# A change to a kernel

A Trainium2 kernel in raw Bass. Each change is traced through the code before it is run; then its result is given, and at the end why.

## The inputs

From the reference program:

~~~python
D_MODEL = 1024
BATCH = 1
SEQ = 512
DEPTH = 1
HEAD_DIM = 64
N_FOX_HEADS = 8
N_SB_HEADS = 8
FOX_WIDTH = N_FOX_HEADS * HEAD_DIM
SB_WIDTH = N_SB_HEADS * HEAD_DIM
N_GROUPS = 4
EXPERTS_PER_GROUP = 4
N_EXPERTS = N_GROUPS * EXPERTS_PER_GROUP
TOP_K_EXPERTS = 2
D_FF_EXPERT = D_MODEL // 2
Q_BLOCK = 128
RMS_EPS = 1e-6
N_MOD = 6
IN_SPLITS = (
    FOX_WIDTH, 2 * FOX_WIDTH, 3 * FOX_WIDTH,
    3 * FOX_WIDTH + N_FOX_HEADS,
    3 * FOX_WIDTH + N_FOX_HEADS + SB_WIDTH,
    3 * FOX_WIDTH + N_FOX_HEADS + 2 * SB_WIDTH,
    3 * FOX_WIDTH + N_FOX_HEADS + 3 * SB_WIDTH,
    3 * FOX_WIDTH + N_FOX_HEADS + 3 * SB_WIDTH + D_MODEL,
)
N_IN = 3 * FOX_WIDTH + N_FOX_HEADS + 3 * SB_WIDTH + 2 * D_MODEL
DEPTH_2 = 2
N_A_LAYERS = (DEPTH_2 + 1) // 2
N_C_LAYERS = DEPTH_2 // 2
D_FF = 4 * D_MODEL
EPS = 1e-6
NEG = -1e30
CONV_WIDTH = D_MODEL // 2
CONV_GROUPS = 8
CONV_K = 3
MLA_HEADS = 8
MLA_NOPE = 64
MLA_ROPE = 32
MLA_V = 64
MLA_KV_RANK = 256
ROPE_THETA = 10000.0
def setup_inputs(seed=0):
    out = dict(first_inputs(seed))
    for name, value in second_inputs(seed + 1).items():
        if name != "x":
            out[name + "_2"] = value
    return out
def setup_inputs(seed=0):
    import zlib
    import numpy as np
    out = dict(_drawn_inputs(seed))
    spreads = {}
    factors = {'norm1_g': 5.952,
     'b_forget': 6.237,
     'norm2_g': 3.916,
     'router_group_b': 7.004,
     'router_expert_b': 8.0,
     'a_q_norm_2': 8.0,
     'a_kv_norm_2': 5.044,
     'c_cmp_pe_k_2': 8.0}
    for name, (base, spread) in spreads.items():
        noise = np.random.default_rng([zlib.crc32(name.encode()), seed]).standard_normal(out[name].shape)
        drawn = base * np.exp(spread * noise) if base else spread * noise
        out[name] = jnp.asarray(drawn.astype(out[name].dtype))
    for name, factor in factors.items():
        out[name] = (out[name] * factor).astype(out[name].dtype)
    return out
~~~

## The kernel

This version passes the check below. Parts that the changes do not touch are left out, as marked.

~~~python
import numpy as np
import concourse.bass as bass
from concourse import mybir
F32 = mybir.dt.float32
F32R = mybir.dt.float32r
BF16 = mybir.dt.bfloat16
I32 = mybir.dt.int32
ALU = mybir.AluOpType
ACT = mybir.ActivationFunctionType
AX = mybir.AxisListType
P = 128
D = 1024
T = 512
NT = T // P
ND = D // P
W = 512
KK = 4
# ... lines 18 to 22 left out
DH = 64
NH1 = 8
# ... lines 25 to 30 left out
NSA_H, NSA_G, NSA_R = 16, 4, 4
# ... lines 32 to 36 left out
VEC_AT = {}
# ... lines 38 to 41 left out
NVEC = _n
SW_FA, SW_KR, SW_GT, SW_RG, SW_RE, SW_N = 0, 8, 40, 88, 92, 108
CH = {}
# ... lines 45 to 48 left out
    CH[_name] = _n
    _n += _rows
GR = {}
# ... lines 52 to 55 left out
    GR[_name] = _n
# ... lines 57 to 122 left out
def program(nc, a, out):
    def sb(name, shape, dt=F32):
        return nc.alloc_sbuf_tensor(name, shape, dt)
    def sem(name):
        return nc.alloc_semaphore(name)
# ... lines 128 to 141 left out
    BIG = sb("BIG", [P, 16384])
    nat_at = nc.sbuf_base
    NAT = sb("NAT", [P, NT, D])
    IDENT = sb("IDENT", [P, P])
    IDB = sb("IDB", [P, P], BF16)
    CMB = sb("CMB", [P, P], BF16)
    SMB = sb("SMB", [P, P], BF16)
# ... lines 149 to 151 left out
    SW = sb("SW", [P, ND, SW_N])
    ROW = sb("ROW", [P, D])
    COLS = sb("COLS", [P, NVEC])
    MCOLS = sb("MCOLS", [P, 48])
    GS = sb("GS", [P, 2, ND])
    COS = sb("COS", [P, NT, 16])
    SIN = sb("SIN", [P, NT, 16])
    score_at = nc.sbuf_base
    SCORE = sb("SCORE", [P, 4, T])
    pt_at = nc.sbuf_base
    PT = sb("PT", [P, 2, NT, P])
    QS = sb("QS", [P, 2, T])
    STAT = sb("STAT", [P, 64])
    PB = [nc.alloc_psum_tensor(f"PB{i}", [P, T], F32) for i in range(8)]
# ... lines 166 to 173 left out
    mod_dram = nc.dram_tensor("mod_scratch", (1, 6 * D), F32).ap()
# ... lines 175 to 181 left out
    acc_done = sem("acc_done")
    acc_free = [sem(f"acc_free{s}") for s in range(2)]
# ... lines 184 to 187 left out
    def wait_apart(eng, s, value):
        eng.wait_ge(s, value)
        eng.sem_inc(waited, 1)
    def part_no(stage, part, turn=0, per_turn=0):
        return SPLIT[stage] + part + turn * per_turn
    def tall(w, k0, c0, kk=KK, width=W):
        return w[k0 * P:(k0 + kk) * P, c0:c0 + width].rearrange("(t p) n -> p t n", p=P)
    def slot_count(n, turn=0, per_turn=0):
        return 16 * (n // SLOTS + 1) + turn * (16 * per_turn // SLOTS)
    def slot(n, kk=KK, width=W):
        if kk == KK and width == W:
            return RING[:, n % SLOTS]
        return RING[:, n % SLOTS].rearrange("p a b -> p (a b)")[:, 0:kk * width].rearrange("p (a b) -> p a b", a=kk)
    high_ready, low_ready = sem("high_parts_written"), sem("low_parts_written")
# ... lines 202 to 207 stand in the diff
    bank_done = sem("bank_complete")
    n_xn, n_tp, aux_in = sem("rows_normed"), sem("norm_transposed"), sem("later_loads")
    n_ht = [sem(f"HT_written{m}") for m in range(2)]
    row_in = sem("gain_row_loaded")
    x_rows = sem("X_rows_updated")
    fg_dve, fg_act = sem("forget_vector"), sem("forget_scalar")
    f_rows_in, f_pads = sem("forget_rows_in"), sem("pads_cleared")
    heads_high, heads_low = sem("head_operands_high"), sem("head_operands_low")
# ... lines 216 to 257 left out
    TMPB = BIG[:, 12 * D + 2 * P:12 * D + 3 * P]
    BF = sb("BF", [NH1, 1])
    MT, SIG = big(4096, ND, T), big(8192, 8, T)
    FY, FA, FN = NAT[0:NH1, 3, 0:T], NAT[0:NH1, 3, T:D], SCORE[0:NH1, 3, :]
# ... lines 262 to 301 left out
    at = [0]
# ... lines 303 to 326 left out
    F = 4
    ADA = [big(4096 * i, ND, W) for i in range(3)]
    XN = big(8192, NT, D)
    ADA_EARLY = [SCORE[:, i, :] for i in range(2)]
    ADA_ROWS = QS[0:1, :, :]
    ADA_ACC = [NAT[:, g // 2, g % 2 * W:g % 2 * W + W] for g in range(6)]
    GATE1 = NAT[0:1, 0, :]
# ... lines 334 to 344 left out
    LATERC = over("LATERC", big_at + 15008 * F, [P, P])
# ... lines 346 to 377 left out
    FKA, FKB = over("FKA", big_at, [P, NH1, T], F32R), over("FKB", big_at + 4096 * F, [P, NH1, T], F32R)
# ... lines 379 to 381 left out
    HALFC = over("HALFC", big_at + 14592 * F, [P, 2, P])
    FLAGC = over("FLAGC", big_at + 14848 * F, [P, 2])
    FWT = over("FWT", big_at + 15360 * F, [P, 2, T], F32R)
    FV = over("FV", nat_at, [P, NT, 4, 3, DH])
# ... lines 386 to 404 left out
    MAX_NO = {t: n for n, t in enumerate(MAX_ORDER)}
    PER_HEAD = len(NSA_BLOCKS) // NSA_H
    block = nc.Block()
    with block as blk:
        @blk.sync
        def _(sp):
            def load(n, src, kk=KK, width=W, turn=0, per_turn=0):
# ... lines 412 to 414 left out
            def halves(n, w, c0, k0=0, turn=0, per_turn=0):
                load(n, tall(w, k0, c0), turn=turn, per_turn=per_turn)
                load(n + 1, tall(w, k0 + KK, c0), turn=turn, per_turn=per_turn)
            ada = a["ada_w"][0]
            def pair(i, c0):
                sp.dma_start(ADA[i], ada[:, c0:c0 + W].rearrange("(t p) n -> p t n", p=P)).then_inc(ada_in[i], 16)
            halves(0, ada, 0)
# ... lines 422 to 428 stand in the diff
            w_cols = [0, 512, 1024, 1544, 2056, 2568]
            halves(CH["qkv"], w_in, w_cols[0])
            sp.wait_ge(n_tp, ND)
            pair(2, 4 * W)
            sp.wait_ge(ada_dve, 1)
            pair(0, 5 * W)
            load(CH["qkv"] + 2, tall(w_in, 0, w_cols[1]))
            sp.wait_ge(ada_dve, 2)
            pair(1, 6 * W)
            load(CH["qkv"] + 3, tall(w_in, KK, w_cols[1]))
            load(CH["qkv"] + 4, tall(w_in, 0, w_cols[2]))
# ... lines 440 to 453 stand in the diff
                sp.wait_ge(fo_free, h + 1)
                sp.dma_start(FSUMS[h % 4:h % 4 + 1, h // 4, :], FROW[src:src + 1, h // 2 % 2, :]).then_inc(fs_in[h % 2], 16)
            pair(0, 8 * W)
            load(CH["qkv"] + 9, tall(w_in, KK, w_cols[4]))
            halves(CH["qkv"] + 10, w_in, w_cols[5])
            sp.wait_ge(ada_dve, 7)
            pair(0, 9 * W)
            for half in range(2):
                n = CH["gates"] + 6 * half
                halves(n, w_in, 3080 + half * W)
                load(n + 2, tall(a["w_branch_fox"][0], 0, half * W))
                if half == 0:
                    sp.wait_ge(zeroed, 3)
                    sp.dma_start(NAT[0:1, 0, :], a["ada_b"][:, 5 * D:6 * D]).then_inc(mod_io, 16)
                else:
                    sp.wait_ge(ada_dve, 9)
# ... lines 470 to 474 left out
            def expert(at_, w, e, k0, c0):
                n = CH["moe"] + at_
                sp.wait_ge(low_ready, part_no("wout", 2 * at_ + 2) if at_ < SLOTS else part_no("moe", 2 * (at_ - SLOTS) + 2))
                sp.dma_start(slot(n), tall(w[0, e], k0, c0)).then_inc(arrived[n % SLOTS], 16)
# ... lines 479 to 555 left out
        BCOL = VEC_AT["ada_b"]
# ... lines 557 to 566 left out
        NM, RSUM = STAT[:, 24:28], STAT[:, 28:32]
        RINV, GSC = STAT[:, 32:36], STAT[:, 36:40]
# ... lines 569 to 594 left out
        def splitter(split, stage, chunks, turn=0, parts_a_turn=0, chunks_a_turn=0):
            done = [0]
            def upto(n):
                while done[0] < min(n, 2 * len(chunks)):
                    q = done[0]
                    split(stage, q, chunks[q // 2], turn, parts_a_turn, chunks_a_turn)
                    done[0] += 1
# ... lines 602 to 620 left out
        def _(act):
            chain = [0]
            def link(ins):
                ins.then_inc(act_chain, 1)
                chain[0] += 1
                act.wait_ge(act_chain, chain[0])
# ... lines 627 to 634 left out
            act.sem_inc(exped, AHEAD)
            first(CROWS, a["c"].rearrange("a (r p) -> (a r) p", p=P))
            first(IDENT[:, :], a["k_ident"])
# ... lines 638 to 641 left out
                rest(VROWS[VEC_AT[name]:VEC_AT[name] + rows, :], src.rearrange("a (r p) -> (a r) p", p=P))
            rest(VROWS[0:8, :], a["c"].rearrange("a (r p) -> (a r) p", p=P))
            rest(TMPB, a["k_strict"])
# ... lines 645 to 665 stand in the diff
            def gate_row():
                act.wait_ge(vec_t, 4)
                for n in range(2):
                    ins = nc.scalar.copy(GATE1[:, n * W:(n + 1) * W], PB[1 + n][0:1, :])
                ins.then_inc(cact, 1)
            def stats(src, squares=NAT, fresh=False):
                for i in range(NT):
                    if fresh:
# ... lines 674 to 678 left out
                nc.scalar.activation(RMS, SS, ACT.Sqrt, bias=EPSC, scale=1.0 / D).then_inc(n_rms, NT)
# ... lines 680 to 686 left out
            def join(stage, rows_again=True):
                k = POST.index(stage)
                act.wait_ge(half_ms, k + 1)
                for i in range(NT):
# ... lines 691 to 697 left out
                    nc.scalar.activation(PRMS[:, one], SSB[:, one], ACT.Sqrt, bias=MSA[:, one], scale=1.0 / D).then_inc(p_rms, 1)
                for i in range(NT if rows_again else 0):
# ... lines 700 to 703 left out
                    nc.scalar.activation(RMS[:, one], SS[:, one], ACT.Sqrt, bias=EPSC, scale=1.0 / D).then_inc(n_rms, 1)
            row_tiles = [0]
            tps = [0]
            def affine(gain, shift):
                for d in range(0, ND, 2):
                    act.wait_ge(n_tp, tps[0] + d + 1)
                    nc.scalar.activation(HT[:, d, :], PB[d][:, :], ACT.Identity, bias=shift[:, d:d + 1],
                                         scale=gain[:, d:d + 1]).then_inc(n_ht[0], 1)
                tps[0] += ND
            def high_rows(gain, upto):
                for d in range(ND):
                    act.wait_ge(n_tp, tps[0] + d + 1)
                    nc.scalar.activation(HTH[:, d, :], PB[d][:, :], ACT.Copy, scale=gain[:, d:d + 1]).then_inc(norm_high, 1)
# ... lines 717 to 735 left out
            def attention(kind):
# ... lines 737 to 739 left out
                for it in range(turns):
                    n0 = AHEAD + u0 + it * U
                    for s in range(U + lag):
                        if s < U:
# ... lines 744 to 746 left out
                            nc.scalar.activation(sc[:, 0:nk], sc[:, 0:nk], ACT.Exp, bias=NM[:, u % 4:u % 4 + 1],
                                                 scale=-1.0, accum_out=RSUM[:, u % 4:u % 4 + 1]).then_inc(exped, 1)
# ... lines 749 to 755 left out
            for i in range(NT):
                link(nc.scalar.activation(XN[:, i, :], X[:, i, :], ACT.Square, accum_out=SS[:, i:i + 1]))
                nc.scalar.activation(RMS[:, i:i + 1], SS[:, i:i + 1], ACT.Sqrt, bias=EPSC, scale=1.0 / D).then_inc(n_rms, 1)
# ... lines 759 to 764 left out
            g = GR["qkv"]
            upto = splitter(split, "qkv", chunk_list("qkv", 12))
            upto(1)
            act.wait_ge(cols, 2)
            act.wait_ge(n_ht[0], ND)
            for d in range(ND):
                nc.scalar.activation(HTH[:, d, :], XT[:, d, :], ACT.Identity, bias=MCOLS[:, d:d + 1],
# ... lines 772 to 803 stand in the diff
                nc.scalar.copy(FQA[64:68, h % 4, :], PB[7][64:68, :]).then_inc(fm_row, 1)
            def fox_move_out(h):
# ... lines 806 to 814 left out
            for n in range(len(FOX_BLOCKS) + 2):
                if n < len(FOX_BLOCKS):
# ... lines 817 to 820 left out
                    nc.scalar.activation(PROB[:, n % 4, 0:T - j * P], PB[(0, 3, 4)[n % 3]][:, 0:T - j * P],
                                         ACT.Exp).then_inc(fp_done, 1)
# ... lines 823 to 828 left out
            for p in range(4):
                ps, even, odd = PB[p], 2 * p, 2 * p + 1
# ... lines 831 to 834 left out
                ins.then_inc(heads_high, 1)
# ... lines 836 to 839 left out
            act.wait_ge(ada_dve, 8)
            for p in range(4):
                ps, even, odd = PB[4 + p], 2 * p, 2 * p + 1
                nc.scalar.copy(SKB[0:DH, even, :], ps[0:DH, :])
                nc.scalar.copy(SKB[DH:P, odd, :], ps[DH:P, :])
                nc.scalar.copy(SKB[0:DH, odd, :], ps[DH:P, :]).then_inc(heads_high, 1)
# ... lines 846 to 859 left out
            for s_ in range(len(SB_UNITS) + 3):
                if s_ < len(SB_UNITS):
# ... lines 862 to 867 left out
                    nc.scalar.activation(SQS[:, s_ % 4, 0:nk], PB[4 + s_ % 3][:, 0:nk], ACT.Sigmoid,
                                         scale=-1.0).then_inc(sb_beta, 1)
                if s_ >= 3:
                    sb_move_probs(s_ - 3)
            act.wait_ge(mod_io, 32)
# ... lines 873 to 945 left out
            def expert(E, e):
                act.wait_ge(x_tp, AHEAD + E + 1)
                for d in range(4):
                    ins = nc.scalar.activation(XST[e % 2][:, d, :], PB[rows_banks(E)[0]][:, d * P:(d + 1) * P], ACT.Identity,
                                               bias=MCOLS[:, 24 + d:25 + d], scale=GS[:, 1, d:d + 1])
# ... lines 951 to 1076 left out
            nc.scalar.copy(SWGH[:, :, 32:48], SW[:, :, SW_GT:SW_GT + NSA_H]).then_inc(narrow_high, 1)
# ... lines 1078 to 1081 left out
            act.sem_inc(acc_free[0], 1)
# ... lines 1083 to 1091 left out
            def keys_high(b, bank):
# ... lines 1093 to 1096 left out
                for j in range(2):
                    ps, even, odd = PB[bank + j], b * NSA_G + 2 * j, b * NSA_G + 2 * j + 1
# ... lines 1099 to 1102 left out
                    nc.scalar.copy(NKB[0:DH, odd, :], ps[DH:P, :]).then_inc(k_high, 1)
# ... lines 1104 to 1108 left out
            for m in range(2):
                act.wait_ge(c_mm, 2 + m)
                nc.scalar.activation(HD[:, m, :, :].rearrange("p a b -> p (a b)"), PB[m][0:DH, 0:NSA_G * NCMP],
                                     ACT.Gelu_apprx_tanh, bias=BC[:, m:m + 1]).then_inc(c_act, 1)
# ... lines 1113 to 1135 left out
            for n in range(len(NSA_BLOCKS) + 2):
                if n < len(NSA_BLOCKS):
# ... lines 1138 to 1142 left out
                    nc.scalar.activation(PROB[0:rows, n % 4, 0:width], PB[n % 3][0:rows, 0:width], ACT.Exp).then_inc(p_done, 1)
# ... lines 1144 to 1159 left out
        def _(pool):
            chain = [0]
            def link(ins):
                ins.then_inc(pool_chain, 1)
# ... lines 1164 to 1190 stand in the diff
                link(nc.gpsimd.tensor_copy(FQA[64:68, h % 4, :], FLAGC[64:68, 0:1].broadcast_to([4, T])))
                link(nc.gpsimd.tensor_copy(FQB[DH:P, h % 4, :], src))
                high = FQA[0:DH, h % 4, :] if h % 2 == 0 else FQB[DH:P, h % 4, :]
                nc.gpsimd.tensor_tensor(FQB[0:DH, h % 4, :], src, high.bitcast(F32), ALU.subtract).then_inc(fq_ready, 1)
                pool.wait_ge(fq_ready, h + 1)
            pool.wait_ge(fs_done, len(FOX_BLOCKS))
            nc.gpsimd.memset(SQ2[DH:P, :, :].bitcast(F32), 0.0).then_inc(f_pads, 1)
            pool.wait_ge(f_pads, 9)
            pool.wait_ge(acc_done, GR["qkv"] + 8)
# ... lines 1200 to 1203 left out
            pool.wait_ge(ada_dve, 10)
# ... lines 1205 to 1253 left out
            for i in range(NT):
                kv = KVN[:, i, :].rearrange("p (h d) -> p h d", h=MLA_H)
                nc.gpsimd.tensor_copy(KN[:, i, :, 0:NOPE], kv[:, :, 0:NOPE])
                nc.gpsimd.tensor_copy(KN[:, i, :, NOPE:QK_D],
                                      KR2[:, i, :].unsqueeze(1).broadcast_to([P, MLA_H, ROPE_D])).then_inc(m_kn, 1)
# ... lines 1259 to 1280 left out
            for h in range(NSA_H):
# ... lines 1282 to 1291 left out
                nc.gpsimd.tensor_tensor(NQB[0:DH, h % 4, :], src, high.bitcast(F32), ALU.subtract).then_inc(q_ready, 1)
                pool.wait_ge(q_ready, h + 1)
        @blk.tensor
        def _(pe):
# ... lines 1296 to 1299 left out
            def await_set(g, turn=0, per_turn=0):
                pe.wait_ge(acc_free[g % 2], g // 2 + turn * (per_turn // 2))
            def group(g, c, kind, src, chunks=2, turn=0, groups_a_turn=0, chunks_a_turn=0, k_base=0,
                      k_total=None, opens=True, closes=True):
                if opens:
                    await_set(g, turn, groups_a_turn)
# ... lines 1306 to 1329 left out
            def split_group(g, stage, q0, kind, parts=4, wait_norm=None, midway=None, midway_at=2, by_bank=False):
                await_set(g)
                x = input_buffers(stage)
                for m in range(parts):
                    q = q0 + m
                    pe.wait_ge(low_ready, part_no(stage, q) + 1)
                    w = tuple(t[:, q % 2] for t in weight_buffers(stage))
                    for b in range(4):
                        for k in range(2):
                            kk = 2 * (q % 2) + k if kind == "D" else 2 * m + k
                            if wait_norm is not None and (b == 0 or m == 0 and k == 0):
                                pe.wait_ge(norm_low, wait_norm - ND + max(kk, b) + 1)
                            for n, ins in enumerate(three(PB[4 * (g % 2) + b][:, :], w, k, x, kk, kind,
                                                          slice(b * P, (b + 1) * P), m == 0 and k == 0,
                                                          m == parts - 1 and k == 1)):
                                if b == 0 and k == 0 and n == 0:
                                    ins.then_inc(part_begun, 1)
                                if b == 0 and k == 0 and n == 1 and q % 2 == 0:
                                    begin(ins, None)
                        if by_bank and m == parts - 1 and b < NT - 1:
                            ins.then_inc(bank_done, 1)
                    if midway is not None and m == midway_at:
                        midway()
                ins.then_inc(acc_done, 1)
            pe.sem_inc(acc_done, GR["mod"])
            pe.sem_inc(tp, AHEAD)
            pe.sem_inc(qk, AHEAD)
            pe.sem_inc(pv, AHEAD)
            pe.sem_inc(x_tp, AHEAD)
            def ada_rows(g):
                await_set(GR["mod"] + g)
# ... lines 1361 to 1369 left out
            def ada_columns(at, src, rows, bank=5):
                for j in range(4):
                    ins = pe.matmul(PB[bank][:, 2 * (at + j):2 * (at + j) + 2], src[:, j * P:(j + 1) * P], ONES[0:rows, 0:2],
                                    start=True, stop=True)
                return ins
            def ada_sums(groups, accs, bank):
                for n, g in enumerate(groups):
                    ins = pe.matmul(PB[bank + n][0:1, :], ONES[:, 0:1], accs[g], start=True, stop=True)
                ins.then_inc(vec_t, 1)
            pe.wait_ge(loaded, 32)
            pe.transpose(PB[7][:, 0:8], CROWS, IDENT[0:8, 0:8]).then_inc(vec_t, 1)
            pe.wait_ge(cact, 1)
            ada_rows(0)
            for d in range(ND):
                if d > 5:
                    pe.wait_ge(n_ht[0], d - 5)
                for i in range(NT):
                    if d == 0:
                        pe.wait_ge(n_xn, i + 1)
                    ins = pe.transpose(PB[XT_BANK[d]][:, i * P:(i + 1) * P], XN[:, i, d * P:(d + 1) * P], IDENT[:, :])
                ins.then_inc(n_tp, 1)
            pe.wait_ge(n_ht[0], 5)
            pe.wait_ge(loaded_rest, 16 * (len(VECS) + 2))
# ... lines 1393 to 1405 stand in the diff
                    pe.wait_ge(n_xn, rows[0] * NT + i + 1)
                    for d in range(ND):
                        ins = pe.transpose(PB[d][:, i * P:(i + 1) * P], NAT[:, i, d * P:(d + 1) * P], IDENT[:, :])
# ... lines 1409 to 1453 left out
            def heads_T(d, bank):
                pe.wait_ge(normed, AHEAD + 2 * NT * (d + 1))
                for i in range(NT):
                    ins = pe.transpose(PB[bank][:, i * P:(i + 1) * P], NAT[:, i, d * P:(d + 1) * P], IDENT[:, :])
# ... lines 1458 to 1477 stand in the diff
                if n >= 2:
                    pe.wait_ge(fm_max, n - 1)
                for i in MAX_PARTS[turn]:
                    at_ = 384 if (turn, i) == (1, 0) else 0
                    pe.matmul(bank[:, at_:at_ + (i + 1) * P], FQA[:, h % 4, i * P:(i + 1) * P],
                              FKA[:, h, 0:(i + 1) * P], start=(i == MAX_PARTS[turn][0]), stop=False, skip_group_check=True)
            def fox_max_masks(h, turn):
                n = 3 * h + turn
                bank = PB[1 + n % 2]
                for i in MAX_PARTS[turn]:
                    at_ = 384 if (turn, i) == (1, 0) else 0
                    ins = pe.matmul(bank[:, at_ + i * P:at_ + (i + 1) * P], IDB[:, :], CMB[:, :], start=False, stop=True,
                                    skip_group_check=True)
                ins.then_inc(fm_done, 1)
            def fox_max_T(h):
                pe.wait_ge(fm_max, 3 * h + 3)
                if h == 0:
                    pe.wait_ge(fg_dve, 3)
# ... lines 1496 to 1500 left out
            def fox_spread(p):
                pe.wait_ge(fw_ready, p // 2 + 1)
                if p == 0:
                    pe.wait_ge(fm_row, NH1)
# ... lines 1505 to 1527 left out
            pe.wait_ge(cact, 2)
            pe.wait_ge(cols, 3)
            pe.wait_ge(f_rows_in, 32)
            pe.wait_ge(heads_low, 1)
# ... lines 1532 to 1561 left out
            def sb_scores(u):
# ... lines 1563 to 1568 left out
                pe.matmul(dst[:, i * P:nk], IDB[:, :], SMB[:, :], start=False, stop=True).then_inc(sz_done, 1)
# ... lines 1570 to 1694 left out
            def gate_up_split(e, after):
                pe.wait_ge(x_lo, e + 1)
                for j in range(8):
                    q, bank = 8 * e + j, PB[(2, 7)[e % 2]] if j < 4 else PB[3]
# ... lines 1699 to 1859 left out
            for m in range(3, 5):
                await_set(g + m + 1)
                bank = 4 * ((g + m + 1) % 2)
# ... lines 1863 to 1901 left out
            def maxima(h, b, turn):
                n = MAX_NO[h, b, turn]
                bank, grp = PB[3 + n % 2], h // NSA_R
# ... lines 1905 to 1916 left out
            def max_masks(h, b, turn):
                bank = PB[3 + MAX_NO[h, b, turn] % 2]
# ... lines 1919 to 2025 left out
        def _(dve):
            chain = [0]
            def link(ins):
                ins.then_inc(dve_chain, 1)
                chain[0] += 1
                dve.wait_ge(dve_chain, chain[0])
            V = nc.vector
            for s in (scored, normed, ev[0], ev[1]):
                dve.sem_inc(s, AHEAD)
            for s in (acc_free[0], acc_free[1], act_done, y_ev):
                dve.sem_inc(s, 1)
            V.memset(EPS2, EPS * EPS)
            V.memset(EPSC, EPS).then_inc(consts_cast, 1)
            V.memset(ONES[:, :], 1.0)
# ... lines 2040 to 2046 stand in the diff
                        ins = V.tensor_scalar(acc, w, ck, None, ALU.mult)
                    else:
                        ins = V.scalar_tensor_tensor(out=acc, in0=w, scalar=ck, in1=acc, op0=ALU.mult, op1=ALU.add)
                    if k < ND - 1:
                        link(ins)
                    else:
                        ins.then_inc(ada_dve, 1)
# ... lines 2054 to 2078 left out
            def low_rows(gain, upto):
                for d in range(ND):
                    dve.wait_ge(norm_high, highs[0] + d + 1)
                    V.scalar_tensor_tensor(out=HTL[:, d, :], in0=PB[d][:, :], scalar=gain[:, d:d + 1], in1=HTH[:, d, :].bitcast(F32),
                                           op0=ALU.mult, op1=ALU.subtract).then_inc(norm_low, 1)
# ... lines 2084 to 2127 left out
            def attention(kind, bias, dst):
# ... lines 2129 to 2131 left out
                for it in range(turns):
                    n0 = AHEAD + u0 + it * U
                    per_unit = 2 if kind == "nsa" else 1
                    for s in range(U + lag + 1):
# ... lines 2136 to 2159 left out
                        if s > lag:
# ... lines 2161 to 2165 left out
                            scale = (GSC if kind == "nsa" else RINV)[:, u % 4:u % 4 + 1]
                            if b == 0:
                                V.tensor_scalar(o, PB[6 + u % 2][:, 0:DH], scale, None, ALU.mult).then_inc(normed, 1)
                            else:
                                dve.wait_ge(normed, n0 + u)
                                V.scalar_tensor_tensor(out=o, in0=PB[6 + u % 2][:, 0:DH], scalar=scale, in1=o,
# ... lines 2172 to 2174 left out
                dve.wait_ge(n_rms, rms_no[0])
                link(V.reciprocal(RSTD[:, i:i + 1], RMS[:, i:i + 1]))
                V.tensor_scalar(XN[:, i, :], X[:, i, :], RSTD[:, i:i + 1], None, ALU.mult).then_inc(n_xn, 1)
# ... lines 2178 to 2188 stand in the diff
            upto(1)
            dve.wait_ge(vec_t, 3)
            link(V.tensor_tensor(MCOLS[:, 0:16], PB[5][:, 0:32:2], COLS[:, BCOL:BCOL + 16], ALU.add))
            norm = VEC_AT["norm1_g"]
            V.scalar_tensor_tensor(out=GS[:, 0, :], in0=MCOLS[:, 8:16], scalar=1.0, in1=COLS[:, norm:norm + 8],
                                   op0=ALU.add, op1=ALU.mult).then_inc(cols, 1)
            dve.wait_ge(cols, 2)
            dve.wait_ge(n_ht[0], ND)
            for d in range(ND):
                link(V.tensor_scalar(EXACT[d], XT[:, d, :], GS[:, 0, d:d + 1], MCOLS[:, d:d + 1], ALU.mult, ALU.add))
# ... lines 2199 to 2241 stand in the diff
            link(V.tensor_copy(FPARTS[:, 0, :], FY))
            link(V.tensor_tensor(FA, FY, FPARTS[:, 0, :].bitcast(F32), ALU.subtract))
# ... lines 2244 to 2252 stand in the diff
            ins.then_inc(fg_dve, 1)
            def fox_reduce(h, turn):
                n = 3 * h + turn
# ... lines 2256 to 2258 left out
                    ins = V.tensor_reduce(FMX[:, h, i, 3:4], PB[1 + n % 2][:, at_:at_ + (i + 1) * P], AX.X, ALU.max, negate=True)
                ins.then_inc(fm_max, 1)
            def fox_weights(batch):
# ... lines 2262 to 2268 stand in the diff
                V.tensor_tensor(FWT[DH:DH + 4, batch, :], sums, FWT[0:4, batch, :].bitcast(F32), ALU.subtract).then_inc(fw_ready, 1)
            def fox_gather(p):
# ... lines 2271 to 2275 left out
            for h in range(NH1):
                for t in range(NT):
                    if h + 2 < NH1 and t < 3:
# ... lines 2279 to 2281 left out
                    if h == NH1 - 2 and t > 1:
# ... lines 2283 to 2289 left out
            dve.sem_inc(acc_free[1], 1)
# ... lines 2291 to 2294 left out
            for p in range(4):
                ps, even, odd = PB[p], 2 * p, 2 * p + 1
                dve.wait_ge(heads_high, 4 + p + 1)
# ... lines 2298 to 2303 left out
            ins.then_inc(heads_low, 1)
            dve.wait_ge(heads_low, 2)
            dve.sem_inc(acc_free[0], 1)
# ... lines 2307 to 2311 left out
            for p in range(4):
                ps, even, odd = PB[4 + p], 2 * p, 2 * p + 1
                dve.wait_ge(heads_high, 8 + p + 1)
# ... lines 2315 to 2318 left out
            ins.then_inc(heads_low, 1)
            dve.wait_ge(heads_low, 3)
            dve.sem_inc(acc_free[1], 1)
# ... lines 2322 to 2325 left out
            for s_ in range(len(SB_UNITS) + 4):
# ... lines 2327 to 2334 left out
                if s_ == 9:
                    norm = VEC_AT["norm2_g"]
                    dve.wait_ge(vec_t, 6)
# ... lines 2338 to 2345 left out
            dve.sem_inc(acc_free[1], 1)
# ... lines 2347 to 2351 left out
            for half in range(2):
                for m in range(2):
                    if m == 0:
                        if half == 0:
                            dve.wait_ge(mod_io, 48)
# ... lines 2357 to 2743 left out
            def values_and_low(b, bank):
# ... lines 2745 to 2750 left out
                for j in range(2):
                    ps, even, odd = PB[bank + j], b * NSA_G + 2 * j, b * NSA_G + 2 * j + 1
# ... lines 2753 to 2769 left out
            def reduce_max(h, b, turn):
                n = MAX_NO[h, b, turn]
                dve.wait_ge(m_done, n + 1)
                bank = PB[3 + n % 2]
# ... lines 2774 to 2856 left out
~~~

## The check

Each version is built for the chip and then run in the instruction-level simulator with its race detector on. The run must end, and the outputs must be finite and agree with the reference within bounds. A version can fail by a data race, a semaphore race, a deadlock, NaN or inf, wrong values, a read of memory that it has not written, or a refusal by the build. The simulator fills memory that was never written with NaN and refuses most reads of bytes that still belong to an earlier tile.

## Change 1, to the kernel above

~~~diff
--- before.py
+++ after.py
@@ -202,6 +202,7 @@
     part_begun = sem("part_begun")
     norm_high, norm_low = sem("norm_high_parts"), sem("norm_low_parts")
     ada_in = [sem(f"ada_pair_in{i}") for i in range(3)]
+    ada_half_in = sem("ada_pair1_first_half_in")
     ada_dve, loaded_late = sem("ada_summed"), sem("loaded_late")
     vec_t, cols, cact, mod_io = sem("vectors_transposed"), sem("columns_ready"), sem("c_silu"), sem("mod_moved")
     n_sq, n_rms, p_rms, half_ms = sem("half_squares_summed"), sem("rms_ready"), sem("post_rms_ready"), sem("half_mean_squares")
@@ -422,7 +423,9 @@
             sp.dma_start(X[:, :, :], a["x"][0].rearrange("(i p) d -> p i d", p=P)).then_inc(aux_in, 16)
             pair(0, 2 * W)
             halves(2, ada, W)
-            pair(1, 3 * W)
+            for half in range(2):
+                sp.dma_start(ADA[1][:, KK * half:KK * half + KK, :], tall(ada, KK * half, 3 * W)).then_inc(
+                    ada_half_in if half == 0 else ada_in[1], 16)
             sp.wait_ge(zeroed, 1)
             sp.dma_start(GATE1, a["ada_b"][:, 2 * D:3 * D]).then_inc(mod_io, 16)
             w_in = a["w_in"][0]
@@ -440,14 +443,14 @@
             sp.wait_ge(ada_dve, 3)
             pair(2, 7 * W)
             load(CH["qkv"] + 5, tall(w_in, KK, w_cols[2]))
-            halves(CH["qkv"] + 6, w_in, w_cols[3])
-            sp.wait_ge(cact, 2)
-            sp.dma_start(mod_dram[:, 2 * D:3 * D], GATE1).then_inc(mod_io, 16)
             sp.wait_ge(fg_dve, 2)
             sp.dma_start(f_dram.rearrange("x h n -> h x n"), FPARTS[:, :, :].bitcast(F32)).then_inc(f_rows_in, 16)
             sp.wait_ge(f_pads, 2)
             sp.wait_ge(f_rows_in, 16)
             sp.dma_start(FKA[64:67, :, :].bitcast(F32), f_dram).then_inc(f_rows_in, 16)
+            halves(CH["qkv"] + 6, w_in, w_cols[3])
+            sp.wait_ge(cact, 2)
+            sp.dma_start(mod_dram[:, 2 * D:3 * D], GATE1).then_inc(mod_io, 16)
             load(CH["qkv"] + 8, tall(w_in, 0, w_cols[4]))
             for h in range(NH1):
                 src = DH if h % 2 == 0 else 0
@@ -645,21 +648,6 @@
             rest(BIG[:, 12 * D + 3 * P:12 * D + 4 * P], a["k_caus"][:, T - P:T])
             act.wait_ge(vec_t, 1)
             nc.scalar.activation(CACT, PB[7][:, 0:8], ACT.Silu).then_inc(cact, 1)
-            late_loads = [
-                (SW[:, :, SW_FA:SW_FA + 8], a["w_in"][0][:, 1536:1544].rearrange("(t p) n -> p t n", p=P)),
-                (BF[:, :], a["b_forget"].rearrange("a b -> b a")),
-                (LATERC[:, :], a["k_later_keys"]),
-                (HALFC[:, :, :], a["k_halves"].rearrange("p (s n) -> p s n", s=2)),
-                (FLAGC[64:68, :], a["k_flags"]),
-                (SW[:, :, SW_RG:SW_RG + 4], a["router_group_w"][0].rearrange("(t p) n -> p t n", p=P)),
-                (SW[:, :, SW_RE:SW_RE + 16], a["router_expert_w"][0].rearrange("(t p) n -> p t n", p=P)),
-                (SW[:, :, SW_GT:SW_GT + 48], a["c_w_in_2"][0][:, 2560:2608].rearrange("(t p) n -> p t n", p=P)),
-                (COS[:, :, :], a["k_cos"].rearrange("p (a b) -> p a b", a=NT)),
-                (SIN[:, :, :], a["k_sin"].rearrange("p (a b) -> p a b", a=NT)),
-                (SW[:, :, SW_KR:SW_KR + 32], a["a_w_in_2"][0][:, 2560:2592].rearrange("(t p) n -> p t n", p=P))]
-            def late(first_load, last_load):
-                for dst, src in late_loads[first_load:last_load]:
-                    act.dma_start(dst, src).then_inc(loaded_late, 16)
             def ada_row(m):
                 act.wait_ge(acc_done, GR["mod"] + m + 1)
                 nc.scalar.copy(ADA_ROWS[:, m, :], PB[4 * m][0:1, :]).then_inc(acc_free[m], 1)
@@ -772,32 +760,30 @@
                                      scale=GS[:, 0, d:d + 1]).then_inc(norm_high, 1)
                 if d == 1:
                     upto(2)
-            upto(3)
-            late(0, 5)
             upto(4)
-            late(5, 8)
-            upto(5)
-            late(8, 11)
-            upto(6)
             act.wait_ge(loaded_late, 16 * NLATE)
             nc.scalar.copy(FWH, SW[:, :, SW_FA:SW_FA + NH1]).then_inc(narrow_high, 1)
+            upto(5)
             evac(g, lambda b: FQ[:, b, :], scale=DH ** -0.5)
+            upto(6)
+            act.wait_ge(fg_dve, 1)
+            link(nc.scalar.activation(FA, FY, ACT.Abs))
+            link(nc.scalar.activation(FA, FA, ACT.Exp, scale=-1.0))
+            nc.scalar.activation(FA, FA, ACT.Ln, bias=1.0).then_inc(fg_act, 1)
             upto(9)
-            gate_row()
-            act.wait_ge(acc_done, g + 2)
+            act.wait_ge(acc_done, g + 3)
             act.wait_ge(ada_dve, 5)
             for p in range(4):
-                ps, even, odd = PB[4 + p], 2 * p, 2 * p + 1
+                ps, even, odd = PB[p], 2 * p, 2 * p + 1
                 nc.scalar.copy(FKA[0:DH, even, :], ps[0:DH, :])
                 nc.scalar.copy(FKB[0:DH, even, :], ps[0:DH, :])
                 nc.scalar.copy(FKB[DH:P, odd, :], ps[DH:P, :])
                 nc.scalar.copy(FKA[0:DH, odd, :], ps[DH:P, :])
                 nc.scalar.copy(FKB[0:DH, odd, :], ps[DH:P, :]).then_inc(heads_high, 1)
-            act.wait_ge(fg_dve, 1)
-            link(nc.scalar.activation(FA, FY, ACT.Abs))
-            link(nc.scalar.activation(FA, FA, ACT.Exp, scale=-1.0))
-            nc.scalar.activation(FA, FA, ACT.Ln, bias=1.0).then_inc(fg_act, 1)
-            upto(11)
+                if p in (0, 2):
+                    upto(10 + p // 2)
+            upto(12)
+            gate_row()
             upto(13)
             def fox_max_row(h):
                 act.wait_ge(fmt_done, h + 1)
@@ -1164,27 +1150,42 @@
                 chain[0] += 1
                 pool.wait_ge(pool_chain, chain[0])
             nc.gpsimd.memset(NAT[:, 0, :], 0.0).then_inc(zeroed, 1)
+            late_loads = [
+                (SW[:, :, SW_FA:SW_FA + 8], a["w_in"][0][:, 1536:1544].rearrange("(t p) n -> p t n", p=P)),
+                (BF[:, :], a["b_forget"].rearrange("a b -> b a")),
+                (LATERC[:, :], a["k_later_keys"]),
+                (HALFC[:, :, :], a["k_halves"].rearrange("p (s n) -> p s n", s=2)),
+                (FLAGC[64:68, :], a["k_flags"]),
+                (SW[:, :, SW_RG:SW_RG + 4], a["router_group_w"][0].rearrange("(t p) n -> p t n", p=P)),
+                (SW[:, :, SW_RE:SW_RE + 16], a["router_expert_w"][0].rearrange("(t p) n -> p t n", p=P)),
+                (SW[:, :, SW_GT:SW_GT + 48], a["c_w_in_2"][0][:, 2560:2608].rearrange("(t p) n -> p t n", p=P)),
+                (COS[:, :, :], a["k_cos"].rearrange("p (a b) -> p a b", a=NT)),
+                (SIN[:, :, :], a["k_sin"].rearrange("p (a b) -> p a b", a=NT)),
+                (SW[:, :, SW_KR:SW_KR + 32], a["a_w_in_2"][0][:, 2560:2592].rearrange("(t p) n -> p t n", p=P))]
+            pool.wait_ge(ada_dve, 2)
+            for dst, src in late_loads:
+                pool.dma_start(dst, src).then_inc(loaded_late, 16)
             pool.wait_ge(loaded_late, 16 * NLATE)
             nc.gpsimd.tensor_copy(LKB[:, :], LATERC[:, :])
             link(nc.gpsimd.tensor_copy(HALF[:, :, :], HALFC[:, :, :]))
             pool.wait_ge(ada_dve, 4)
-            nc.gpsimd.memset(FKA[64:P, :, :].bitcast(F32), 0.0).then_inc(f_pads, 1)
-            pool.wait_ge(f_pads, 1)
-            nc.gpsimd.tensor_copy(FKA[64:68, :, :].rearrange("p a b -> p (a b)"),
-                                  FLAGC[64:68, 1:2].broadcast_to([4, NH1 * T])).then_inc(f_pads, 1)
-            pool.wait_ge(f_pads, 2)
-            pool.wait_ge(mod_io, 32)
-            pool.wait_ge(cols, 3)
-            nc.gpsimd.memset(FV[:, :, :, 1, :], 1.0).then_inc(f_pads, 1)
+            for half in range(2):
+                nc.gpsimd.memset(FKA[64:P, 4 * half:4 * half + 4, :].bitcast(F32), 1.0).then_inc(f_pads, 1)
+                pool.wait_ge(f_pads, half + 1)
             nc.gpsimd.memset(FWT[:, :, :].bitcast(F32), 0.0).then_inc(f_pads, 1)
-            pool.wait_ge(f_pads, 4)
+            pool.wait_ge(f_pads, 3)
             pool.wait_ge(ada_dve, 6)
-            pool.wait_ge(acc_free[0], GR["qkv"] // 2 + 2)
+            pool.wait_ge(acc_free[0], GR["qkv"] // 2 + 1)
             for h in range(NH1):
                 src = FQ[h % 2 * DH:h % 2 * DH + DH, h // 2, :]
+                if h == 2:
+                    pool.wait_ge(mod_io, 32)
+                    pool.wait_ge(cols, 3)
+                    nc.gpsimd.memset(FV[:, :, :, 1, :], 1.0).then_inc(f_pads, 1)
+                    pool.wait_ge(f_pads, 6)
                 if h < 4:
                     nc.gpsimd.memset(FQA[64:P, h, :].bitcast(F32), 0.0).then_inc(f_pads, 1)
-                    pool.wait_ge(f_pads, 5 + h)
+                    pool.wait_ge(f_pads, (4, 5, 7, 8)[h])
                 else:
                     pool.wait_ge(fs_done, NT * (h - 3))
                 link(nc.gpsimd.tensor_copy(FQA[0:DH, h % 4, :], src))
@@ -1393,13 +1394,16 @@
             pe.transpose(PB[6][:, 0:NVEC], VROWS, IDENT[0:NVEC, 0:NVEC]).then_inc(vec_t, 1)
             ada_rows(1)
             pe.wait_ge(n_ht[0], 4)
+            def ada_row_T(m):
+                pe.wait_ge(acc_free[m], 2)
+                for j in range(4):
+                    pe.transpose(PB[5][:, 8 * m + 2 * j:8 * m + 2 * j + 1], ADA_ROWS[:, m, j * P:(j + 1) * P], IDENT[0:1, 0:1])
+            ada_row_T(0)
+            pe.wait_ge(ada_dve, 1)
+            ada_columns(8, ADA_EARLY[0], P)
+            ada_row_T(1)
             pe.wait_ge(ada_dve, 2)
-            ada_columns(8, ADA_EARLY[0], P)
-            ada_columns(12, ADA_EARLY[1], P)
-            pe.wait_ge(acc_free[0], 2)
-            ada_columns(0, ADA_ROWS[:, 0, :], 1)
-            pe.wait_ge(acc_free[1], 2)
-            ada_columns(4, ADA_ROWS[:, 1, :], 1).then_inc(vec_t, 1)
+            ada_columns(12, ADA_EARLY[1], P).then_inc(vec_t, 1)
             rows = [1]
             def rows_to_T():
                 for i in range(NT):
@@ -1458,20 +1462,22 @@
                 ins.then_inc(o_tp, 1)
             g = GR["qkv"]
             split_group(g, "qkv", 0, "T", wait_norm=NORM_LOW["qkv"])
-            split_group(g + 1, "qkv", 4, "T")
-            await_set(g + 2)
-            pe.wait_ge(ada_dve, 4)
-            ada_sums((0, 1), ADA_ACC, 1)
+            await_set(g + 1)
             pe.wait_ge(narrow_low, 1)
             for k in range(ND):
                 for n, (w, x) in enumerate(((FWH, HTH), (FWH, HTL), (FWL, HTH))):
-                    ins = pe.matmul(PB[0][0:NH1, :], w[:, k, :], x[:, k, :], start=(k == 0 and n == 0),
+                    ins = pe.matmul(PB[4][0:NH1, :], w[:, k, :], x[:, k, :], start=(k == 0 and n == 0),
                                     stop=(k == ND - 1 and n == 2))
             ins.then_inc(acc_done, 1)
-            pe.wait_ge(ada_dve, 6)
-            ada_columns(0, ADA_ACC[2], P, bank=3)
-            ada_columns(4, ADA_ACC[3], P, bank=3).then_inc(vec_t, 1)
-            split_group(g + 3, "qkv", 8, "N")
+            split_group(g + 2, "qkv", 4, "T")
+            def ada_gate_and_shift():
+                pe.wait_ge(acc_free[0], (g + 2) // 2 + 1)
+                pe.wait_ge(ada_dve, 4)
+                ada_sums((0, 1), ADA_ACC, 1)
+                pe.wait_ge(ada_dve, 6)
+                ada_columns(0, ADA_ACC[2], P, bank=3)
+                ada_columns(4, ADA_ACC[3], P, bank=3).then_inc(vec_t, 1)
+            split_group(g + 3, "qkv", 8, "N", midway=ada_gate_and_shift, midway_at=2)
             def fox_maxima(h, turn):
                 n = 3 * h + turn
                 bank = PB[1 + n % 2]
@@ -2040,7 +2046,8 @@
             dve.wait_ge(loaded, 32)
             V.tensor_copy(IDB[:, :], IDENT[:, :])
             def ada_part(pair, turn, acc, k0, count, fresh=False):
-                dve.wait_ge(ada_in[pair], 16 * turn)
+                if turn:
+                    dve.wait_ge(ada_in[pair], 16 * turn)
                 for k in range(k0, k0 + count):
                     w, ck = ADA[pair][:, k, :], CACT[:, k:k + 1]
                     if fresh and k == 0:
@@ -2178,11 +2185,11 @@
             tps[0] += ND
             dve.wait_ge(cact, 1)
             ada_part(0, 1, ADA_EARLY[0], 0, ND, fresh=True)
-            ada_part(1, 1, ADA_EARLY[1], 0, ND, fresh=True)
+            dve.wait_ge(ada_half_in, 16)
+            ada_part(1, 0, ADA_EARLY[1], 0, KK, fresh=True)
+            ada_part(1, 1, ADA_EARLY[1], KK, KK)
             dve.wait_ge(vec_t, 2)
             V.tensor_copy(COLS[:, :], PB[6][:, 0:NVEC]).then_inc(cols, 1)
-            V.tensor_copy(SMB[:, :], TMPB)
-            V.tensor_copy(CMB[:, :], BIG[:, 12 * D + 3 * P:12 * D + 4 * P])
             dve.wait_ge(cols, 1)
             g = GR["qkv"]
             upto = splitter(split, "qkv", chunk_list("qkv", 12))
@@ -2199,43 +2206,28 @@
                 dve.wait_ge(norm_high, d + 1)
                 V.tensor_tensor(HTL[:, d, :], EXACT[d], HTH[:, d, :].bitcast(F32), ALU.subtract).then_inc(norm_low, 1)
                 if d == 3:
+                    V.tensor_copy(SMB[:, :], TMPB)
+                    V.tensor_copy(CMB[:, :], BIG[:, 12 * D + 3 * P:12 * D + 4 * P])
                     upto(2)
             upto(3)
             dve.wait_ge(mod_io, 16)
             ada_part(2, 1, ADA_ACC[0], 0, 4)
             upto(4)
             ada_part(2, 1, ADA_ACC[0], 4, 4)
-            upto(5)
-            ada_part(0, 2, ADA_ACC[1], 0, 4)
-            upto(6)
-            ada_part(0, 2, ADA_ACC[1], 4, 4)
             dve.wait_ge(loaded_late, 16 * NLATE)
             dve.wait_ge(narrow_high, 1)
             V.tensor_tensor(FWL, SW[:, :, SW_FA:SW_FA + NH1], FWH.bitcast(F32), ALU.subtract).then_inc(narrow_low, 1)
             V.memset(FMX[:, :, :, 0:3], 1.0)
+            upto(5)
+            ada_part(0, 2, ADA_ACC[1], 0, 8)
+            dve.wait_ge(acc_done, g + 2)
+            V.tensor_scalar(FY, PB[4][0:NH1, :], BF[:, 0:1], None, ALU.add).then_inc(fg_dve, 1)
+            dve.wait_ge(fg_dve, 1)
+            dve.sem_inc(acc_free[1], 1)
+            link(V.tensor_scalar(FN, FY, -1.0, 0.0, ALU.mult, ALU.max))
+            upto(6)
+            ada_part(1, 2, ADA_ACC[2], 0, 4, fresh=True)
             upto(7)
-            ada_part(1, 2, ADA_ACC[2], 0, 4, fresh=True)
-            upto(8)
-            ada_part(1, 2, ADA_ACC[2], 4, 4)
-            upto(9)
-            ada_part(2, 2, ADA_ACC[3], 0, 8, fresh=True)
-            dve.wait_ge(acc_done, g + 2)
-            for p in range(4):
-                ps, even, odd = PB[4 + p], 2 * p, 2 * p + 1
-                dve.wait_ge(heads_high, p + 1)
-                V.tensor_tensor(FKB[DH:P, even, :], ps[0:DH, :], FKA[0:DH, even, :].bitcast(F32), ALU.subtract)
-                ins = V.tensor_tensor(FKB[DH:P, odd, :], ps[DH:P, :], FKB[DH:P, odd, :].bitcast(F32), ALU.subtract)
-            ins.then_inc(heads_low, 1)
-            dve.wait_ge(heads_low, 1)
-            dve.sem_inc(acc_free[1], 1)
-            dve.wait_ge(acc_done, g + 3)
-            V.tensor_scalar(FY, PB[0][0:NH1, :], BF[:, 0:1], None, ALU.add).then_inc(fg_dve, 1)
-            dve.wait_ge(fg_dve, 1)
-            dve.sem_inc(acc_free[0], 1)
-            link(V.tensor_scalar(FN, FY, -1.0, 0.0, ALU.mult, ALU.max))
-            upto(10)
-            dve.wait_ge(vec_t, 5)
-            V.tensor_tensor(MCOLS[:, 24:32], PB[3][:, 0:16:2], COLS[:, BCOL + 24:BCOL + 32], ALU.add).then_inc(cols, 1)
             dve.wait_ge(fg_act, 1)
             link(V.tensor_tensor(FN, FN, FA, ALU.add))
             link(V.tensor_tensor_scan(FY, ONES[0:NH1, :], FN, 0.0, ALU.mult, ALU.add))
@@ -2244,9 +2236,30 @@
             link(V.tensor_copy(FPARTS[:, 1, :], FA))
             link(V.tensor_tensor(FA, FA, FPARTS[:, 1, :].bitcast(F32), ALU.subtract))
             V.tensor_copy(FPARTS[:, 2, :], FA).then_inc(fg_dve, 1)
+            upto(8)
+            ada_part(1, 2, ADA_ACC[2], 4, 4)
+            upto(9)
+            ada_part(2, 2, ADA_ACC[3], 0, 4, fresh=True)
+            dve.wait_ge(acc_done, g + 3)
+            for p in range(4):
+                ps, even, odd = PB[p], 2 * p, 2 * p + 1
+                dve.wait_ge(heads_high, p + 1)
+                V.tensor_tensor(FKB[DH:P, even, :], ps[0:DH, :], FKA[0:DH, even, :].bitcast(F32), ALU.subtract)
+                ins = V.tensor_tensor(FKB[DH:P, odd, :], ps[DH:P, :], FKB[DH:P, odd, :].bitcast(F32), ALU.subtract)
+                if p == 3:
+                    ins.then_inc(heads_low, 1)
+                if p in (0, 2):
+                    upto(10 + p // 2)
+                if p == 0:
+                    ada_part(2, 2, ADA_ACC[3], 4, 4)
+            dve.wait_ge(heads_low, 1)
+            dve.sem_inc(acc_free[0], 1)
+            upto(12)
+            dve.wait_ge(vec_t, 5)
+            V.tensor_tensor(MCOLS[:, 24:32], PB[3][:, 0:16:2], COLS[:, BCOL + 24:BCOL + 32], ALU.add).then_inc(cols, 1)
             upto(13)
             dve.wait_ge(acc_done, g + 4)
-            dve.wait_ge(f_pads, 3)
+            dve.wait_ge(f_pads, 6)
             for j in range(NT):
                 ins = V.tensor_copy(FV[:, j, :, 0:3:2, :],
                                     PB[4 + j][:, :].rearrange("p (a two d) -> p a two d", two=2, d=DH))
@@ -2262,7 +2275,7 @@
                 for par in range(2):
                     dve.wait_ge(fs_in[par], 32 * (batch + 1))
                 if batch == 0:
-                    dve.wait_ge(f_pads, 4)
+                    dve.wait_ge(f_pads, 3)
                 sums = FSUMS[0:4, batch, :]
                 link(V.reciprocal(sums, sums))
                 link(V.tensor_copy(FWT[0:4, batch, :], sums))
~~~

### Trace

1. The hunks in order.
- `ada_half_in` is a new semaphore.
- SP loads ADA[1] in two halves, on `ada_half_in` and `ada_in[1]`.
- SP sends FPARTS out and FKA[64:67] in before qkv chunks 6 and 7; GATE1's store follows them.
- ACT loses `late_loads`, and its `upto` calls, forget chain and `gate_row` are reordered. Keys now come from PB[0..3].
- Pool issues the late loads. FKA's pad is memset to 1.0 in halves, the `f_pads` numbers shift, the FV memset sits at h == 2, and the wait on `acc_free[0]` is lower by one.
- PE uses `ada_row_T` transposes into PB[5]. The narrow group becomes g+1 in PB[4], keys become g+2, and the ada sums run midway in g+3.
- DVE gets a `turn` of 0, later SMB/CMB copies, an earlier forget chain and keys interleaved with splits. Its `f_pads` waits become 6 and 3.

2. ADA[1] halves. `tall(ada, KK * half, 3 * W)` is [P,4,512], matching ADA[1][:, 0:4] and [:, 4:8]. DVE waits `ada_half_in` 16, then `ada_part(1, 0, ..., 0, KK, fresh=True)` skips its own wait and links k=0..3. The second call waits `ada_in[1]` 16, and k=7 gives `ada_dve` 2. The next pair(1) raises `ada_in[1]` to 32, which turn 2 awaits. The two halves use different semaphores, and SP issues the next pair(1) only after `ada_dve` 2, so no intermediate count can pass for a landed half.

3. `ada_row_T`. Row m goes to PB[5] columns 8m+2j, one fp32 column each. The removed calls wrote 2(at+j) with at = 0 and 4, the same even columns. MCOLS reads `PB[5][:, 0:32:2]`, so the now unwritten odd columns are never read. ADA_ROWS is fp32 and IDENT[0:1,0:1] matches K=1; four-byte transposes have no pairing trouble. Each waits `acc_free[m]` 2, given by the initial 1 plus `ada_row(m)`. The last matmul carries `vec_t` 3, and the Trainium skill's TensorE page states that matmuls complete in program order. EARLY[0] is read after `ada_dve` 1 and EARLY[1] after 2.

4. Late loads on Pool. Every reader waits `16 * NLATE`, the whole sum, so arrival order is immaterial. The DMAs do not transpose, so the Pool queue is legal. LATERC, HALFC and FLAGC lie in BIG at 14592 to 15136, outside all three ADA buffers (0 to 12288) and the constants at 12544 to 12800. Does an earlier tenant such as EXACT sit there? Its placement is in left-out lines. In the before version ACT issued these loads after `upto(3)`, which no printed wait orders after the EXACT reads of d=4..7. That is weak evidence against such a tenant, and nothing printed shows an overlap.

5. SMB/CMB copies. They now follow d == 3 in the EXACT loop and read BIG 12544 to 12800. The printed tenants ADA, FKA, FKB, LATERC, HALFC and FWT miss that range. HTH, HTL, EXACT and FQ are declared in left-out lines. A later FQ evacuation follows group g, whose matmuls wait for all eight `norm_low`, which come after these copies. A hidden EXACT or HTH overlap stays open without a printed sign of it.

6. FKA pad of 1.0. Is the zero lost? FQA[64:P] is memset to 0 for slots 0..3, and only rows 64:68 are later written, so rows 68..127 give 0 × 1. Rows 64:67 receive the DMA. Row 67 stays 1; FMX holds 1.0 in entries 0:3 and the negated maximum in entry 3, and its transpose becomes FQA[64:68], so row 67 must multiply by 1. SP waits `f_pads` 2, and Pool waits after each half. The pad writes only start after `ada_dve` 4, the last read of ADA[0] before FKA takes its bytes.

7. `f_pads` by hand: halves 1, 2; FWT 3; h=0 4; h=1 5; FV 6; h=2 7; h=3 8; SQ2 9. The tuple (4, 5, 7, 8), DVE's 6 for FV and 3 for FWT, and the kept `wait_ge(f_pads, 9)` all agree. Pool waits after each increment, so no two are open at once. FV overlays ADA_ACC and GATE1 in NAT; its waits `mod_io` 32 and `cols` 3 cover the store and the matmul reads.

8. Groups and banks. The initial increment and `ada_row_T`'s threshold 2 suggest GR["mod"]=2 and g=4.
- g uses banks 0..3. ACT's evac frees them, `acc_free[0]` 3, which is Pool's `GR//2 + 1`: FQ is complete.
- g+1 is PB[4]; DVE reads FY at `acc_done` g+2 and frees `acc_free[1]` to 3.
- g+2 waits `acc_free[0]` 3; ACT and DVE read keys from PB[0..3] at g+3.
- g+3 waits `acc_free[1]` 3 and uses banks 4..7; values are read at g+4.
- The ada sums wait `acc_free[0]` 4, given after `heads_low` 1, which follows ACT's `heads_high`. PB[1..3] are therefore unread.

DVE then reads PB[3] while ACT reads PB[1] and PB[2]: separate banks. `fox_maxima` begins after PE waits `cact` 2 and `cols` 3.

9. Does the split order cycle? With two weight buffers, writing part q needs part q-1 begun.
- DVE `upto(5)` needs part 3 begun, in group g. Then FY needs only g+1, with `narrow_low` given earlier.
- `upto(6)` needs part 4 begun: PE g+2 needs evac(g), which ACT does after `upto(5)`.
- `upto(7)` needs ACT's part 6, issued after `fg_act`; ACT waits only `fg_dve` 1, already given.
- `upto(9)` needs part 7 begun in g+2.
- In the key loop, p=0 needs part 8 begun. g+3 may start, with `acc_free[1]` given before. p=2 needs part 9 begun, whose low part came at p=0.
- PE's midway after m=2 waits for `heads_low` and `ada_dve` 6. Both DVE duties need only parts up to 10, already available; ACC[3] finishes at p=0.
- `upto(12)` needs part 10 begun, before midway.

The suspected cycle closes because midway sits after m=2 and not earlier.

10. SP order. Before `fg_dve` 2, SP has loaded chunks 0..5 and pairs through 7W. DVE reaches `fg_dve` 2 needing chunk 3 and pairs already issued. `f_pads` 2 needs `ada_dve` 4, earlier on DVE. Chunks 6 and 7 serve part 12 and later, first wanted after `cols` 3 on DVE. GATE1's store waits `cact` 2, from `gate_row`, after `vec_t` 4. Pool reaches h=2 without needing SP otherwise. No cycle.

11. Early writes. ACT writes FKB after `ada_dve` 5, the last ADA[1] read, and FQA is written after `ada_dve` 6. FY and FA use NAT row 3, outside ADA_ACC; FN uses SCORE row 3, outside ADA_EARLY. FPARTS is written earlier than before and its place is in left-out lines. SP's store waits `fg_dve` 2, and FY, FA and FN pass through `link` or `fg_dve`/`fg_act`. The closing `V.tensor_copy(FPARTS[:, 2, :], FA).then_inc(fg_dve, 1)` follows linked writes.

12. Weighing. Semaphore counts, banks and split order close. What remains is unseen overlap under the late loads, FPARTS and TMPB, for which no printed line speaks. The riskiest new access is PE writing PB[1..3] midway through g+3, closed by `pe.wait_ge(acc_free[0], (g + 2) // 2 + 1)`. The forecast is a pass.

Verdict before the run: it passes the check (chance of passing: 73 in 100).

### Result

The version passed the check. It also gave the right result on a Trainium2 chip.

## Why change 1 passed

A near version failed with a data race:

~~~text
RaceCondition: Serialization hazard (Pool instruction with Q7 core 0 writing SBUF partitions 64-79 then Pool instruction with Q7 core 4 writing SBUF partitions 64-79): the earlier instruction is Pool instruction #20 and engine Pool is only synchronized with Pool instructions through #18 when the current instruction issues; two Q7 cores both reading, or both writing, the same 16 SBUF partitions at the same time can corrupt data and hang the Pool engine (seen on trn2 hardware). Make the Pool engine wait for the earlier instruction's completion before it issues the current one.
Earlier instruction:
[cut]
~~~

From that version to this one:

~~~diff
--- before.py
+++ after.py
@@ -1172,4 +1172,5 @@
             for half in range(2):
                 nc.gpsimd.memset(FKA[64:P, 4 * half:4 * half + 4, :].bitcast(F32), 1.0).then_inc(f_pads, 1)
+                pool.wait_ge(f_pads, half + 1)
             nc.gpsimd.memset(FWT[:, :, :].bitcast(F32), 0.0).then_inc(f_pads, 1)
             pool.wait_ge(f_pads, 3)
@@ -1182,4 +1183,5 @@
                     pool.wait_ge(cols, 3)
                     nc.gpsimd.memset(FV[:, :, :, 1, :], 1.0).then_inc(f_pads, 1)
+                    pool.wait_ge(f_pads, 6)
                 if h < 4:
                     nc.gpsimd.memset(FQA[64:P, h, :].bitcast(F32), 0.0).then_inc(f_pads, 1)
~~~

The place most easily broken is the run of Pool memsets that start at different partitions. `FKA[64:P, ...]` and `FQA[64:P, h, :]` start at partition 64, while `FWT[:, :, :]` and `FV[:, :, :, 1, :]` start at 0. Cores count from the operand's start partition, so core 0 writes partitions 64-79 in the first kind and core 4 writes them in the second. Program order on Pool does not hold the second back until the first is complete; the Trainium skill's GPSIMD page says consecutive Pool instructions are no barrier between cores, and the message adds that two cores both writing the same 16 partitions at the same time can corrupt data and hang the Pool engine.

In this version `pool.wait_ge(f_pads, half + 1)` makes Pool wait for each FKA half before the next memset, so the second half is complete before FWT's. `pool.wait_ge(f_pads, 6)` does the same between the FV memset and the FQA memset at h == 2.

The near version lacked both waits. Its message, core 0 then core 4 writing partitions 64-79, fits the second FKA half followed by the FWT memset; that pair is likely, since the message as printed is cut. The FV then FQA pair would have the cores the other way round, 4 then 0; its failure alone was not run.

The trace in hindsight. The forecast was right. Step 7 came nearest: "Pool waits after each increment, so no two are open at once" is the fact that decides the case, but it was used to close the semaphore count, not the overlap of Q7 cores on partitions 64-79. Step 6 likewise noted "Pool waits after each half" without that reason. The closing step named the PE writes to PB[1..3] as riskiest, which was not where the near version broke. One sentence overreaches: step 9 ends by saying that the cycle closes because midway sits after m=2 "and not earlier". By that step's own rule a place after m=1 would do as well, since the p=2 split needs only part 9 begun; after m=0 it would not. Steps 4, 5 and 11 rested on left-out placements of EXACT, HTH, FQ and FPARTS; the pass settles those doubts for the simulator, and the chip run gave the right result too.

To carry over. When Pool memsets or copies are split or moved so that neighbours start at different partitions, map each one's cores from its own start partition and look for a completion wait between any two whose different cores touch the same 16 partitions, even where the tensors do not overlap.
